# A change to a kernel

A Trainium2 kernel in Tile. Each change is traced through the code before it is run; then its result is given, and at the end why.

## The inputs

From the reference program:

~~~python
D_MODEL = 1024
BATCH = 1
SEQ = 512
DEPTH = 1
CHUNK = 64
MIX_WIDTH = D_MODEL
CONV_WIDTH = MIX_WIDTH // 2
CONV_HEADS = 8
CONV_K = 3
POOL_WIDTH = MIX_WIDTH - CONV_WIDTH
POOL_WINDOWS = (2, 4, 8, 16)
POOL_GROUPS = len(POOL_WINDOWS)
POOL_GW = POOL_WIDTH // POOL_GROUPS
IN_PROJ = 3 * CONV_WIDTH + POOL_WIDTH
N_GROUPS = 4
EXPERTS_PER_GROUP = 8
TOP_K_EXPERTS = 2
D_EXPERT = D_MODEL // 4
PLE_DIM = 256
LN_EPS = 1e-5
DEEPNORM_ALPHA = (2.0 * DEPTH) ** 0.25
DEEPNORM_BETA = (8.0 * DEPTH) ** -0.25
kernel_name = "hybrid_conv_pool_hmoe_deepnorm_block"
_drawn_inputs = setup_inputs
def setup_inputs(seed: int = 0) -> dict:
    key = jax.random.key(seed)
    ks = jax.random.split(key, 26)
    f32 = jnp.float32
    nrm = lambda k, shape, s: (jax.random.normal(k, shape, f32) * s)
    E = EXPERTS_PER_GROUP
    return {
        "x": nrm(ks[0], (BATCH, SEQ, D_MODEL), 1.0),
        "p": nrm(ks[1], (DEPTH, BATCH, SEQ, PLE_DIM), 1.0),
        "ln_in_g": 1.0 + nrm(ks[2], (D_MODEL,), 0.02),
        "ln_in_b": nrm(ks[3], (D_MODEL,), 0.02),
        "w_in": nrm(ks[4], (DEPTH, D_MODEL, IN_PROJ), D_MODEL ** -0.5),
        "conv_w": nrm(ks[5], (DEPTH, CONV_K, CONV_WIDTH), CONV_K ** -0.5),
        "conv_b": nrm(ks[6], (DEPTH, CONV_WIDTH), 0.02),
        "pool_w": nrm(ks[7], (DEPTH, POOL_GROUPS, POOL_GW, POOL_GW), POOL_GW ** -0.5),
        "pool_scale": 1.0 + nrm(ks[8], (DEPTH, POOL_WIDTH), 0.02),
        "w_out": nrm(ks[9], (DEPTH, MIX_WIDTH, D_MODEL), MIX_WIDTH ** -0.5 * DEEPNORM_BETA),
        "ln1_g": 1.0 + nrm(ks[10], (DEPTH, D_MODEL), 0.02),
        "ln1_b": nrm(ks[11], (DEPTH, D_MODEL), 0.02),
        "w_rg": nrm(ks[12], (DEPTH, D_MODEL, N_GROUPS), D_MODEL ** -0.5),
        "b_rg": nrm(ks[13], (DEPTH, N_GROUPS), 0.01),
        "w_re": nrm(ks[14], (DEPTH, N_GROUPS, D_MODEL, E), D_MODEL ** -0.5),
        "b_re": nrm(ks[15], (DEPTH, N_GROUPS, E), 0.01),
        "w_gate": nrm(ks[16], (DEPTH, N_GROUPS, E, D_MODEL, D_EXPERT), D_MODEL ** -0.5),
        "w_up": nrm(ks[17], (DEPTH, N_GROUPS, E, D_MODEL, D_EXPERT), D_MODEL ** -0.5),
        "w_down": nrm(ks[18], (DEPTH, N_GROUPS, E, D_EXPERT, D_MODEL), D_EXPERT ** -0.5 * DEEPNORM_BETA),
        "w_pg": nrm(ks[19], (DEPTH, D_MODEL, D_MODEL), D_MODEL ** -0.5),
        "b_pg": nrm(ks[20], (DEPTH, D_MODEL), 0.02),
        "w_ple": nrm(ks[21], (DEPTH, PLE_DIM, D_MODEL), PLE_DIM ** -0.5 * DEEPNORM_BETA),
        "ln2_g": 1.0 + nrm(ks[22], (DEPTH, D_MODEL), 0.02),
        "ln2_b": nrm(ks[23], (DEPTH, D_MODEL), 0.02),
    }
def setup_inputs(seed=0):
    import zlib
    import numpy as np
    out = dict(_drawn_inputs(seed))
    spreads = {}
    factors = {'conv_b': 5.587,
     'pool_scale': 6.178,
     'b_rg': 31.277,
     'b_re': 17.923,
     'b_pg': 29.514,
     'ln2_g': 8.036,
     'ln2_b': 8.24,
     'ln_in_b': 3.905}
    for name, (base, spread) in spreads.items():
        noise = np.random.default_rng([zlib.crc32(name.encode()), seed]).standard_normal(out[name].shape)
        drawn = base * np.exp(spread * noise) if base else spread * noise
        out[name] = __import__('jax').numpy.asarray(drawn.astype(out[name].dtype))
    for name, factor in factors.items():
        out[name] = (out[name] * factor).astype(out[name].dtype)
    return out
~~~

## The kernel

This version passes the check below. Parts that the changes do not touch are left out, as marked.

~~~python
import numpy as np
from contextlib import ExitStack
import concourse.bass as bass
import concourse.tile as tile
from concourse import mybir
from concourse.bass import ds
from concourse._compat import with_exitstack
F32 = mybir.dt.float32
F32R = mybir.dt.float32r
BF16 = mybir.dt.bfloat16
F16 = mybir.dt.float16
U32 = mybir.dt.uint32
I32 = mybir.dt.int32
AF = mybir.ActivationFunctionType
OP = mybir.AluOpType
AX = mybir.AxisListType
PSUM = bass.MemoryType.PSUM
DRAM = bass.MemoryType.DRAM
P = 128
T = 512
NC = T // P
D = 1024
KD = D // P
E = 32
EPG = 8
NG = 4
F = 256
CK = 3
WINDOWS = (2, 4, 8, 16)
ALPHA = 2.0 ** 0.25
EPS = 1e-5
NST = 4
SEQ = 'qhpqhpqpppp'
_Q = [tuple((18 + 4 * i + j, 32) for j in range(4)) for i in range(3)]
_H = [((4, 96), (30, 32)), ((5, 96), (31, 32))]
_P = [((6 + 2 * i, 64), (7 + 2 * i, 64)) for i in range(6)]
ORDER_S = [((0, 64), (1, 64)), ((2, 64), (3, 64))] + [{"q": _Q, "h": _H, "p": _P}[k].pop(0) for k in SEQ]
def _layout():
    slots, cap, g0 = [], {}, {}
    def slot(*lanes):
        s = len(slots)
        q, out = 0, []
        for r, w in lanes:
            cap[r], g0[r] = w, s * P + q
            while w:
                m = 64 if (w >= 64 and q % 64 == 0) else 32
                out.append((q, m, r))
                q += m
                w -= m
        slots.append(out)
    for lanes in ORDER_S:
        slot(*lanes)
    return slots, [cap[r] for r in range(E)], [g0[r] for r in range(E)]
SLOTS, CAP, G0 = _layout()
NS = len(SLOTS)
NOV = 8
# ... lines 57 to 64 left out
NPAR = _n
NPA = _c["lb"].stop
ROWS = ("ln_in_g", "ln_in_b", "ln1_g", "ln1_b", "ln2_g", "ln2_b", "b_pg")
BIG = 8192.0
# ... lines 69 to 83 left out
    key = np.array([2.0 ** 23 - 2.0 ** 16 * e if e < NST else 32 - e for e in range(E)])
# ... lines 85 to 90 left out
    rows = np.stack([f(k).reshape(-1) for k in ROWS])
# ... lines 92 to 113 left out
def block_kernel(ctx: ExitStack, tc: tile.TileContext, I, out):
    nc = tc.nc
    V, A, G, PE, SP = nc.vector, nc.scalar, nc.gpsimd, nc.tensor, nc.sync
    const = ctx.enter_context(tc.tile_pool(name="const", bufs=1))
    p1 = ctx.enter_context(tc.tile_pool(name="p1", bufs=1))
    small = ctx.enter_context(tc.tile_pool(name="small", bufs=1))
    ps = ctx.enter_context(tc.tile_pool(name="ps", bufs=1, space=PSUM))
    dram = ctx.enter_context(tc.tile_pool(name="dram", bufs=1, space=DRAM))
    ctx.enter_context(tc.manual_schedule())
    _pi = [0]
    banks = {"u": [0, 1, 2, 3], "t": [4, 5, 6, 7]}
    def pst(tag, nm="", shape=(P, 512), dt=F32):
        _pi[0] += 1
        banks[tag].append(banks[tag].pop(0))
        return ps.tile(list(shape), dt, tag=f"b{banks[tag][-1]}", name=f"{tag}{_pi[0]}_{nm}")
    def sm(nm, *shape, dt=F32, tag=None, bufs=1):
        return small.tile([P, *shape], dt, tag=tag or nm, bufs=bufs, name=nm)
    def s32(nm, *shape, dt=F32):
        return small.tile([E, *shape], dt, tag=nm, name=nm)
    def tmp(tag, bufs, shape, nm, dt=F32):
        return p1.tile(shape, dt, tag=tag, bufs=bufs, name=nm)
    par = const.tile([P, NPAR], F32, name="par")
    C = {k: par[:, v] for k, v in _c.items()}
    idn = C["ident"]
    tok = const.tile([P, NC, D], F32, name="tok")
    wrt = const.tile([P, KD, 40], F32, name="wrt")
    ob = const.tile([P, P], BF16, name="ob")
    ub = const.tile([P, P], BF16, name="ub")
    onr = const.tile([P, P], F32R, name="onr")
    onf = onr.bitcast(F32)
    eps_t = const.tile([P, 1], F32, name="eps_t")
    sgn = const.tile([P, 1], F32, name="sgn")
    h1d = dram.tile([1 + T, D], F32, name="h1d")
    SLOT = {}
    def mm3(o, lh, ll, rh, rl, start, stop):
        PE.matmul(o, lh, rh, start=start, stop=False)
        PE.matmul(o, lh, rl, start=False, stop=False)
        PE.matmul(o, ll, rh, start=False, stop=stop)
    stt_, mvt, rst, nmt = {}, {}, {}, {}
    def ln_part(key, src, h, n=2):
        if h == 0:
            stt_[key] = sm(f"st{key}", n, 6, tag=f"st{n}", bufs=4)
        V.bn_stats(stt_[key][:, h, :], src[:, h * (D // n):(h + 1) * (D // n)])
    def ln_var(key):
        mvt[key] = sm(f"mv{key}", 2, tag="mv", bufs=4)
        V.bn_aggr(mvt[key], stt_[key])
        rst[key] = sm(f"rs{key}", 1, tag="rs", bufs=4)
        A.activation(rst[key], mvt[key][:, 1:2], AF.Sqrt, bias=eps_t)
    def ln_rs(key):
        V.reciprocal(rst[key], rst[key])
    def ln_nm(key):
        nmt[key] = sm(f"nm{key}", 1, tag="nm", bufs=4)
        V.tensor_scalar(nmt[key], mvt[key][:, 0:1], rst[key], -1.0, OP.mult, OP.mult)
    raws, wsp = {}, {}
    def load_raw(n, parts=1):
        raws[n] = tmp(f"raw{n % 2}", 1, [P, 2, D], f"raw_{n}")
        if n < 8:
            src = I["win"][ORDER[n]]
        else:
            src = I["wout"][n - 8].rearrange("p (j k) n -> p j (k n)", j=2)
        for j in range(parts):
            js = slice(j * 2 // parts, (j + 1) * 2 // parts)
            SP.dma_start(raws[n][:, js, :], src[:, js, :])
    def split(n, js=(0, 1), eng=None, mid=None):
        if n not in wsp:
            if n < 10:
# ... lines 180 to 198 left out
    ORDER = [4, 2, 0, 6, 7, 5, 3, 1]
# ... lines 200 to 222 left out
    warm = sm("warm", 1)
# ... lines 224 to 233 left out
    def norm0(c):
        if c < 2:
            lo, hi = tok[:, c, 0:512], tok[:, c, 512:D]
            A.activation(lo, lo, AF.Identity, bias=nmt[c], scale=rst[c])
            G.tensor_scalar(hi, hi, rst[c], nmt[c], OP.mult, OP.add)
        else:
            G.tensor_scalar(tok[:, c, :], tok[:, c, :], rst[c], nmt[c], OP.mult, OP.add)
    def tr0(half):
        hps[half] = [pst("t", f"h{half}") for _ in range(4)]
        for c in range(2):
            for k in range(KD):
                PE.transpose(hps[half][k // 2][:, (k % 2) * 256 + c * P:(k % 2) * 256 + (c + 1) * P],
                             tok[:, 2 * half + c, k * P:(k + 1) * P], idn)
    fulls = {}
    def full0(half, kk):
        fulls[half, kk] = tmp(("cv", "ct")[kk % 2], 2, [P, 2, 256], f"full{half}{kk}")
        for i in range(2):
            src, dst = hps[half][kk][:, i * 256:(i + 1) * 256], fulls[half, kk][:, i, :]
            g, b = C["lg"][:, 2 * kk + i:2 * kk + i + 1], C["lb"][:, 2 * kk + i:2 * kk + i + 1]
            if i == 0:
                A.activation(dst, src, AF.Identity, bias=b, scale=g)
            else:
                V.tensor_scalar(dst, src, g, b, OP.mult, OP.add)
    def split0(half, kk):
        sl = slice(half * 256, half * 256 + 256)
        A.copy(hTh2[kk][:, :, sl], fulls[half, kk])
        (G if kk % 2 else V).tensor_sub(hTl2[kk][:, :, sl], fulls[half, kk], hTh2[kk][:, :, sl].bitcast(F32))
    ups = {}
    def umm(n, j, half, ks):
        if (n, j) not in ups:
            ups[n, j] = pst("u", f"u{n}{j}")
        o = ups[n, j]
        ns = slice(0, 512) if half is None else slice(half * 256, half * 256 + 256)
        h, l = wsp[n]
        for k in ks:
            kn = slice(k * P, (k + 1) * P)
            mm3(o[:, ns], h[j][:, kn], l[j][:, kn], hTh[k][:, ns], hTl[k][:, ns], k == 0, k == KD - 1)
# ... lines 271 to 322 left out
    yTl = [tmp(f"yl{i}", 1, [P, KD, 256], f"yTl{i}", F32R) for i in range(2)]
    def put_y(k, full):
        for i in range(2):
            f = full[:, i * 256:(i + 1) * 256]
            A.copy(yTh[i][:, k, :], f)
            V.tensor_sub(yTl[i][:, k, :], f, yTh[i][:, k, :].bitcast(F32))
# ... lines 329 to 346 left out
    def pool_b(g):
        o = pst("t", f"pw{g}")
        PE.matmul(o, poolw[:, g, :], pm[g], start=True, stop=True)
        fy.reverse()
        full = fy[0]
        V.tensor_scalar_mul(full, o, C["psc"][:, g:g + 1])
        put_y(4 + g, full)
# ... lines 354 to 377 left out
    def residual0():
        for j in range(2):
            A.mul(bc[:, j, :], bc[:, j, :], ALPHA)
        for c in range(NC):
            G.tensor_mul(tok[:, c, :], tok[:, c, :], bc[:, 0, :])
            G.tensor_add(tok[:, c, :], tok[:, c, :], bc[:, 1, :])
        bc1 = tmp("bc", 1, [P, 2, D], "bc1")
        for j in range(2):
            SP.dma_start(bc1[:, j, :], I["rows"][2 + j:3 + j].broadcast_to([P, D]))
        return bc1
    wrg, rbb = const.tile([P, KD, 40], F32, name="wrg"), const.tile([P, 40], F32, name="rbb")
    b1r = {}
    def router_prep(kk):
        for k in range(4 * kk, 4 * kk + 4):
            G.tensor_scalar(wrg[:, k, :], wrt[:, k, :], C["l1g"][:, k:k + 1], 0.0, OP.mult, OP.add)
        b1r[kk] = tmp("full", 2, [P, 4, 40], f"b1r{kk}")
        ks = slice(4 * kk, 4 * kk + 4)
        G.tensor_tensor(b1r[kk], wrt[:, ks, :], C["l1b"][:, ks].unsqueeze(2).broadcast_to([P, 4, 40]), OP.mult)
    def router_bias(kk):
        if kk == 0:
            b1r["p"] = pst("t", "rb")
        for k in range(4):
            PE.matmul(b1r["p"][:, 0:40], onf, b1r[kk][:, k, :], start=(kk + k == 0), stop=(kk == 1 and k == 3))
        if kk == 1:
            V.tensor_tensor(rbb, b1r["p"][:, 0:40], C["rb"], OP.add)
    ple = {}
    def ple_bias():
        raw, hi = tmp("vp", 1, [34, 512], "bpgr"), tmp("pm", 1, [34, 512], "bpgh", F32R)
        r = tmp("rw", 1, [34, 512], "bpg", F32R)
        for h in range(2):
            hs = slice(32 * h, 32 * h + 2)
            b, bh, one2 = raw[hs, :], hi[hs, :], idn[hs, 32 * h + 1:32 * h + 2]
            SP.dma_start(b, I["rows"][6:7, h * 512:(h + 1) * 512].broadcast_to([2, 512]))
            G.tensor_scalar(sgn[hs, :], one2, -2.0, 1.0, OP.mult, OP.add)
            G.tensor_copy(bh, b)
            G.tensor_scalar(b, b, one2, 0.0, OP.mult, OP.add)
            G.tensor_scalar(bh.bitcast(F32), bh.bitcast(F32), sgn[hs, :], 0.0, OP.mult, OP.add)
            G.tensor_add(r[hs, :], b, bh.bitcast(F32))
            ple["b", h] = r[hs, :]
    def ple_loads():
        ple["pT"] = [tmp(("vp", "pm")[k], 1, [P, T], f"pT{k}") for k in range(2)]
        for k in range(2):
            SP.dma_start(ple["pT"][k], I["pT"][:, k, :])
    def ple_loads2(j):
        ple["w", j] = tmp("sp", 2, [P, 2, 256], f"wple{j}")
        SP.dma_start(ple["w", j], I["wple"][j])
    pend = []
    for n in range(8):
        b = ORDER[n]
        for j in range(2):
            if n == 1:
                umm(n, j, 1, range(KD))
            elif n > 1:
                umm(n, j, None, range(KD))
            while pend and (n >= 6 or len(pend) > 1):
                pend.pop(0)()
            if j == 0 and n >= 1:
                split(n + 1, (0,))
                split(n + 1, (1,), G if n < 3 else V)
                load_raw(n + 3)
            u = ups[n, j]
            if b >= 6:
                g = 2 * (b - 6) + j
                pool_a(g, u)
                pend.append(lambda g=g: pool_b(g))
            else:
                conv_epi(b, 2 * (b % 2) + j, u)
        if n in (2, 4):
            router_prep(n // 2 - 1)
        if n == 2:
            bc1 = residual0()
        if n in (4, 6):
            router_bias(n // 2 - 2)
        if n == 5:
            ple_bias()
        if n == 7:
            ple_loads()
            ple_loads2(0)
            ple_loads2(1)
    pieces = [("pg", 0, 0)]
    for s, lanes in enumerate(SLOTS):
        rs = list(dict.fromkeys(r for _, _, r in lanes))
        for j in range(3):
            if s == NS - 1 and j in HALVES:
                pieces += [("half", r, j) for r in rs] + [("rest", r, j) for r in rs]
            else:
                pieces += [("x", r, j) for r in rs]
        if s in PG_AFTER:
            pieces.append(("pg", 1 + PG_AFTER.index(s), 0))
    free = ["ra0"]
    W = {}
    regs = {}
    clk, ready = {"pe": 0.0, "dma": -2.0}, {}
    def pump(n=99, eng=SP):
        while pieces and n and (free or pieces[0][0] == "rest"):
            n -= 1
            kind, r, j = pieces[0]
            if kind != "pg" and r >= NST and "eid" not in regs:
                return
            pieces.pop(0)
            if "eid" in regs:
                clk["dma"] = max(clk["dma"], clk["pe"] + 1.5) + (2.92 if kind in ("pg", "x") else 1.46)
            if kind == "rest":
                SP.dma_start(W["x", r, j][0][:, 1024:], I["wx"][ds(regs[r], 1), j, :, 1024:].rearrange("o p n -> p (o n)"))
                ready["x", r, j] = clk["dma"] + 2.0
                continue
            tag = free.pop(0)
            w = tmp(tag, 1, [P, 2048], f"w_{kind}{r}_{j}")
            if kind == "pg":
                eng.dma_start(w, I["wpg"][r])
            elif r < NST:
                eng.dma_start(w, I["wx"][r, j])
            else:
                if r not in regs:
                    regs[r] = SP.value_load(regs["eid"][r:r + 1, 0:1], min_val=0, max_val=E - 1)
                n_ = 2048 if kind == "x" else 1024
                SP.dma_start(w[:, 0:n_], I["wx"][ds(regs[r], 1), j, :, 0:n_].rearrange("o p n -> p (o n)"))
            key = (kind if kind == "pg" else "x", r, j)
            W[key] = (w, tag)
            ready[key] = clk["dma"] + 2.0
    bc2, ytags = [], []
    def done(*keys):
        for k in keys:
            tag = W.pop(k)[1]
            if tag == "bc" and len(pieces) < 16:
                bc2.append(tmp("bc", 1, [P, 2, D], "bc2"))
            elif k[0] == "x" and not ytags:
                ytags.append(tag)
            else:
                free.append(tag)
        pump()
    lrow = {}
    def last_load():
        for i, tag in enumerate(("vp", "pm", "sp", "sp")):
            lrow[i] = tmp(tag, 2 if tag == "sp" else 1, [1, 512], f"row2{i}")
            SP.dma_start(lrow[i], I["rows"][4 + i // 2:5 + i // 2, (i % 2) * 512:(i % 2) * 512 + 512])
    def last_rows():
        if not bc2:
            bc2.append(tmp("bc", 1, [P, 2, D], "bc2"))
        for i in range(4):
            G.partition_broadcast(bc2[0][:, i // 2, (i % 2) * 512:(i % 2) * 512 + 512], lrow[i])
    h1T = tmp("h1T", 1, [P, KD, T], "h1T")
    korder = [0, 1, 4, 5, 6, 7, 2, 3]
    def wout(c, j, mid=None):
        o = pst("u", f"o{c}{j}")
        h, l = wsp[8 + j]
        i, cs = c // 2, slice((c % 2) * P, (c % 2 + 1) * P)
        for n, k in enumerate(korder):
            if mid and n == 2:
                mid()
            kn = slice((k % 4) * 256, (k % 4 + 1) * 256)
            mm3(o[:, 0:256], yTh[i][:, k, cs], yTl[i][:, k, cs], h[k // 4][:, kn], l[k // 4][:, kn], n == 0, n == KD - 1)
        js = slice(j * 256, (j + 1) * 256)
        def add():
            V.tensor_add(tok[:, c, js], tok[:, c, js], o[:, 0:256])
            ln_part(f"1{c}", tok[:, c, :], j, 4)
        return add
    def ln1(c):
        key = f"1{c}"
        ln_var(key)
        ln_rs(key)
        for h in range(2):
            hs = slice(h * 512, (h + 1) * 512)
            V.tensor_scalar(tok[:, c, hs], tok[:, c, hs], mvt[key][:, 0:1], rst[key], OP.subtract, OP.mult)
    xnT = {}
    def tr1(c):
        for kk in range(2):
            pt = pst("t", f"tr{c}{kk}")
            for k in range(4):
                PE.transpose(pt[:, k * P:(k + 1) * P], tok[:, c, (4 * kk + k) * P:(4 * kk + k + 1) * P], idn)
            xnT[c, kk] = fy[kk].rearrange("p (k t) -> p k t", t=P)
            (A.copy if kk == 0 else V.tensor_copy)(xnT[c, kk], pt.rearrange("p (k t) -> p k t", t=P))
    def h1t(c):
        for k in range(KD):
            A.activation(h1T[:, k, c * P:(c + 1) * P], xnT[c, k // 4][:, k % 4, :], AF.Identity,
                         bias=C["l1b"][:, k:k + 1], scale=C["l1g"][:, k:k + 1])
    def affine1(c, eng=G):
        G.tensor_mul(tok[:, c, :], tok[:, c, :], bc1[:, 0, :])
        G.tensor_add(tok[:, c, :], tok[:, c, :], bc1[:, 1, :])
        eng.dma_start(h1d[1 + c * P:1 + (c + 1) * P, :], tok[:, c, :])
    def scale1(c):
        G.tensor_scalar(tok[:, c, :], tok[:, c, :], ALPHA, 0.0, OP.mult, OP.add)
    L = sm("L", NC, 40)
# ... lines 561 to 564 left out
    def router(c):
        rps[c] = pst("t", f"lg{c}")
        for k in range(KD):
            PE.matmul(rps[c][:, 0:40], xnT[c, k // 4][:, k % 4, :], wrg[:, k, :], start=(k == 0), stop=(k == KD - 1))
# ... lines 569 to 571 left out
        og, sel, es, oe = sm("og", NG), sm("sel", NG, EPG), sm("es", EPG), sm("oe", 2, EPG)
# ... lines 573 to 589 left out
        st = {}
        def emb(k):
            if k == 0:
                st["z"] = pst("u" if j == 0 and c >= 2 else "q", f"pg{j}{c}")
                if c % 2 == 0:
                    sgp[j] = tmp("ct", 2, [P, 2, 256], f"sgp{j}{c}")
                st["s"] = sgp[j][:, c % 2, :]
            PE.matmul(st["z"][:, 256:512], ple["pT"][k][:, cs], ple["w", j][:, k, :], start=(k == 0), stop=(k == 1))
# ... lines 598 to 605 left out
            def add():
                V.tensor_mul(st["s"], st["z"][:, 256:512], st["s"])
                G.tensor_add(tok[:, c, js], tok[:, c, js], st["s"])
# ... lines 609 to 619 left out
    def there():
        if not quanta:
            return False
        j = quanta[0][0]
        return j == 0 or (("pg", j, 0) in W and max(ready["pg", j, 0], ready.get(("w", j), 0)) < clk["pe"])
    def fill(n):
        while n > 0 and quanta and (n > 500 or there()):
            quanta.pop(0)[1]()
            clk["pe"] += 0.43
            n -= 1
    def fill_until(*keys):
        t, n = max(ready[k] for k in keys), 0
        while there() and clk["pe"] + 0.43 * LEAN < t and n < MAXF:
            fill(1)
            n += 1
        clk["pe"] = max(clk["pe"], t)
# ... lines 636 to 644 left out
    G.tensor_copy(ub, C["utri"])
# ... lines 646 to 660 left out
        add = wout(c, 3, (lambda: router(2)) if c == 3 else None)
# ... lines 662 to 722 left out
    def bcE(a):
        return a.unsqueeze(1).broadcast_to([P, NC, E])
# ... lines 725 to 728 left out
    def lists(gp, iotas, ns, nm, oq):
        V.tensor_tensor(gq.rearrange("p (i c) e -> p i c e", i=2), A12,
                        gp.unsqueeze(1).broadcast_to([P, 2, NC, E]), OP.mult)
        gi, si = sm("gi", 2 * NC, 1, dt=I32), sm("si", 2 * NC, 1, dt=I32)
        with nc.allow_low_precision(reason="whole numbers"):
            V.tensor_reduce(gi, gq, AX.X, OP.add)
        V.tensor_scalar(si, gi, 7, None, OP.arith_shift_right)
        V.tensor_scalar(gi, gi, 127, None, OP.bitwise_and)
        oq = oq.rearrange("p (a q) -> p a q", q=P)
        V.tensor_tensor(oq, C["iota"][:, 0:P].unsqueeze(1).broadcast_to([P, 2 * NC, P]),
                        gi.broadcast_to([P, 2 * NC, P]), OP.is_equal)
        osl = sm("osl", 2 * NC, ns, dt=F16, tag="osl")
        V.tensor_tensor(osl, iotas.unsqueeze(1).broadcast_to([P, 2 * NC, ns]),
                        si.broadcast_to([P, 2 * NC, ns]), OP.is_equal)
        r = sm("r0", 2, NC, ns, dt=F16)
        V.tensor_tensor(r, osl.rearrange("p (i c) s -> p i c s", i=2),
                        C["tok1"].unsqueeze(1).unsqueeze(3).broadcast_to([P, 2, NC, ns]), OP.mult)
        tp = pst("t", f"tab{nm}")
        for a in range(2 * NC):
            PE.matmul(tp[:, 0:ns], oq[:, a, :], r[:, a // NC, a % NC, :], start=(a == 0), stop=(a == 2 * NC - 1))
        idx, tkf = sm("idx" + nm, ns, dt=I32), sm("tkf" + nm, ns)
        V.tensor_copy(idx, tp[:, 0:ns])
        V.tensor_scalar(tkf, tp[:, 0:ns], -1.0, None, OP.add)
        return oq, osl, idx, tkf
    def slot_weights(oq, osl, ns, nm, ob_):
        tp = pst("t", f"wt{nm}")
        ob_ = ob_.rearrange("p (a q) -> p a q", q=P)
        V.tensor_copy(ob_, oq)
        for j in range(3):
            r3 = sm(f"r3{j}", 2 * NC, ns, dt=BF16, tag=f"r{(j + 1) % 3}")
            V.tensor_tensor(r3, osl, wparts[j].rearrange("p i c -> p (i c)").unsqueeze(2).broadcast_to(
                [P, 2 * NC, ns]), OP.mult)
            for a in range(2 * NC):
                PE.matmul(tp[:, 0:ns], ob_[:, a, :], r3[:, a, :], start=(j == 0 and a == 0),
                          stop=(j == 2 and a == 2 * NC - 1))
        wsl = sm("wsl" + nm, ns)
        V.tensor_copy(wsl, tp[:, 0:ns])
        return wsl
    xgs, xTs, gps, ohs, acts, aTs, ys = {}, {}, {}, {}, {}, {}, {}
    def gather(s, idx, i, dst=None):
        xgs[s] = tmp(f"x{s % 2}", 1, [P, D], f"xg{s}") if dst is None else dst
        clk["dma"] += 1.46
        G.indirect_dma_start(out=xgs[s], out_offset=None, in_=h1d,
                             in_offset=bass.IndirectOffsetOnAxis(ap=idx[:, i:i + 1], axis=0),
                             bounds_check=T, oob_is_err=False)
    def xtr(s, dst=None):
        xTs[s] = tmp("x2", 1, [P, KD, P], f"xT{s}") if dst is None else dst
        for kk in range(2):
            pt = pst("t", f"xt{s}{kk}")
            for k in range(4):
                PE.transpose(pt[:, k * P:(k + 1) * P], xgs[s][:, (4 * kk + k) * P:(4 * kk + k + 1) * P], idn)
            A.copy(xTs[s][:, 4 * kk:4 * kk + 4, :], pt.rearrange("p (k t) -> p k t", t=P))
    def gate_up(s, lanes, kh, mid=None):
        if kh == 0:
            gps[s] = pst("g" if s < NS else "q", f"gu{s}")
        g = gps[s]
        for k in range(4 * kh, 4 * kh + 4):
            if mid and k % 4 == 2:
                mid()
            for q, m, r in lanes:
                PE.matmul(g[q:q + m, :], xTs[s][:, k, q:q + m],
                          W["x", r, kh][0][:, (k % 4) * 512:(k % 4 + 1) * 512],
                          start=(k == 0), stop=(k == KD - 1), tile_position=(0, q))
        clk["pe"] += 3.45
        done(*[("x", r, kh) for r in dict.fromkeys(r for _, _, r in lanes)])
    def act(s, wsl, tkf, i, oh=None):
        g = gps[s]
        sa = tmp("ct", 2, [P, 2, F], f"sa{s}")
        A.activation(sa[:, 0, :], g[:, 0:F], AF.Sigmoid)
        V.tensor_mul(sa[:, 0, :], g[:, 0:F], sa[:, 0, :])
        V.scalar_tensor_tensor(sa[:, 1, :], g[:, F:2 * F], wsl[:, i:i + 1], sa[:, 0, :], OP.mult, OP.mult)
        acts[s] = sa
        ohs[s] = tmp("cv", 2, [P, T], f"oh{s}", F32R) if oh is None else oh
        V.tensor_scalar(ohs[s], C["iota"], tkf[:, i:i + 1], None, OP.is_equal)
    def atr(s):
        pt = pst("t", f"at{s}")
        for c in range(2):
            PE.transpose(pt[:, c * P:(c + 1) * P], acts[s][:, 1, c * P:(c + 1) * P], idn)
        aTs[s] = tmp("full", 2, [P, 2, P], f"aT{s}")
        A.copy(aTs[s], pt[:, 0:2 * P].rearrange("p (c t) -> p c t", t=P))
    def down(s, lanes, y2=None):
        if y2 is None:
            y2 = tmp(ytags[0] if s < NS - 1 else tl[2], 1, [P, 2, D], f"y{s}", F32R)
        yh, yl = y2[:, 0, :], y2[:, 1, :]
        if s == NS - 1:
            yp = [pst("t", f"y{s}{h}") for h in range(2)]
            order = [(0, 0), (0, 1), (1, 0), (1, 1)]
        else:
            yp = [pst("u", f"y{s}{h}") for h in range(2)]
            order = [(0, 0), (1, 0), (0, 1), (1, 1)]
        for c, h in order:
            hs = slice(h * 512, (h + 1) * 512)
            for q, m, r in lanes:
                PE.matmul(yp[h][q:q + m, :], aTs[s][:, c, q:q + m],
                          W["x", r, 2][0][:, c * D + h * 512:c * D + (h + 1) * 512],
                          start=(c == 0), stop=(c == 1), tile_position=(0, q))
            if c == 0:
                continue
            if s == NS - 1 and h == 1:
                add_rows(s, ZO[0], (0,))
                residual(ZO[2])
            A.copy(yh[:, hs], yp[h])
            V.tensor_sub(yl[:, hs], yp[h], yh[:, hs].bitcast(F32))
            ys[s] = (yh, yl)
        clk["pe"] += 3.6
        done(*[("x", r, 2) for r in dict.fromkeys(r for _, _, r in lanes)])
    def scatter(s, cs=range(NC), mid=None):
        yh, yl = ys[s]
        for c in cs:
            for h in range(2):
                if mid and h:
                    mid()
                hs = slice(h * 512, (h + 1) * 512)
                o = pst("u", f"sc{s}{c}{h}")
                PE.matmul(o, ohs[s][:, c * P:(c + 1) * P], yh[:, hs], start=True, stop=False)
                PE.matmul(o, ohs[s][:, c * P:(c + 1) * P], yl[:, hs], start=False, stop=True)
                V.tensor_add(tok[:, c, hs], tok[:, c, hs], o)
            clk["pe"] += 0.88
    eid = s32("eid", 1, dt=I32)
    G.tensor_copy(eid, ef)
    A.copy(warm[0:E, :], ef)
    pump(99, A)
    regs["eid"] = eid
    pump(PUMPS[2])
    oq, osl, idx, tkf = lists(gp, C["iota"][:, 0:NS], NS, "m", oqm)
    gather(0, idx, 0)
    gather(1, idx, 1)
    pump()
    scale1(2)
    scale1(3)
    gx, wt, dd, dn = sm("gx", NC, NG), sm("wt", 2, NC), sm("dd", NC, 1), sm("dn", NC, 1)
    gsum = sm("gsum", NC, 1)
    V.tensor_tensor(gx, L[:, :, 0:NG], mg[:, :, 0:1].broadcast_to([P, NC, NG]), OP.subtract)
    V.tensor_tensor(dd, me[:, :, 1:2], me[:, :, 0:1], OP.subtract)
    A.activation(gx, gx, AF.Exp)
    A.activation(dd, dd, AF.Exp)
    V.tensor_reduce(gsum, gx, AX.X, OP.add)
    V.reciprocal(gsum, gsum)
    V.tensor_scalar(dn, dd, 1.0, None, OP.add)
# ... lines 868 to 870 left out
    V.tensor_tensor(wt[:, 1, :].unsqueeze(2), dd, dn, OP.mult)
    wparts = [sm(f"wp{j}", 2, NC, dt=BF16) for j in range(3)]
    for j in range(3):
        V.tensor_copy(wparts[j], wt)
        if j < 2:
            V.tensor_tensor(wt, wt, wparts[j], OP.subtract)
    fill(FILL[5])
    xtr(0)
    wsl = slot_weights(oq, osl, NS, "m", oqb)
    for add in hold[1:]:
        add()
    hold.clear()
    free.append("mx")
    pump()
    gate_up(0, SLOTS[0], 0)
    fill(len(quanta) - 3 * 10 * NC)
    gate_up(0, SLOTS[0], 1)
    ov, ui, u = s32("ov", 1), s32("ui", 1, dt=I32), s32("u", 1, dt=BF16)
    nov_t = small.tile([1, 1], I32, tag="nov", name="nov")
    def units():
        capp, capb = pst("t", "cap"), s32("capb", 1, dt=BF16)
        V.tensor_copy(capb, C["capcol"][0:E, :])
        PE.matmul(capp[0:E, 0:1], roT, capb, start=True, stop=True)
        V.tensor_tensor(ov, cnt, capp[0:E, 0:1], OP.subtract)
        V.tensor_scalar(ui, ov, 0.0, 31.0, OP.max, OP.add)
        V.tensor_scalar(ui, ui, 5, None, OP.arith_shift_right)
        V.tensor_copy(u, ui)
    def units_sum():
        nvp = pst("t", "nov")
        PE.matmul(nvp[0:1, 0:1], u, ob[0:E, 0:1], start=True, stop=True)
        V.tensor_copy(nov_t, nvp[0:1, 0:1])
    def overflow():
        nov = nc.values_load(nov_t[0:1, 0:1], min_val=0, max_val=E)
        with tc.If(nov > 0):
            ocp, orp, eop = pst("t", "offc"), pst("t", "offr"), pst("u", "eov")
            scr = tmp("h1T", 1, [P, 2048], "scr")
            oho = tmp("rw", 1, [P, T], "oho", F32R)
            y2o = tmp(free.pop(0), 1, [P, 2, D], "y2o", F32R)
            fa, fb = scr[:, 0:512], scr[0:E, 512:640].bitcast(BF16)
            base, go = fa[:, 0:E], fa[:, P:P + NC * E].rearrange("p (c e) -> p c e", e=E)
            ur, om, om2 = fb[:, 0:P], fb[:, P:P + E], fb[:, P + E:P + 2 * E]
            off, offe, ec = s32("off", 1), s32("offe", 1), s32("ec", 1, dt=BF16)
            PE.matmul(ocp[0:E, 0:1], ub[0:E, 0:E], u, start=True, stop=True)
            V.tensor_copy(off, ocp[0:E, 0:1])
            V.tensor_tensor(offe, off, u, OP.add)
            V.tensor_scalar(om, C["iota"][0:E, 0:E], off, None, OP.is_ge)
            V.tensor_scalar(om2, C["iota"][0:E, 0:E], offe, None, OP.is_lt)
            V.tensor_tensor(om, om, om2, OP.mult)
            V.tensor_copy(ec, C["ecol"][0:E, :])
            PE.matmul(eop[0:E, 0:1], om, ec, start=True, stop=True)
            eov = s32("eov", 1, dt=I32)
            V.tensor_copy(eov, eop[0:E, 0:1])
            V.tensor_copy(ur, u.broadcast_to([E, P]))
            PE.matmul(orp[:, 0:E], ur, ub[0:E, 0:E], start=True, stop=True)
            V.scalar_tensor_tensor(base, orp[:, 0:E], 32.0, ends, OP.mult, OP.subtract)
            V.tensor_scalar(go, gp, BIG, 2.0 * BIG, OP.is_lt, OP.mult)
            V.tensor_tensor(go, go, gp, OP.add)
            V.tensor_tensor(go, go, bcE(base), OP.add)
            V.tensor_scalar(go, go, -BIG, None, OP.add)
            oqo, oslo, idxo, tkfo = lists(go, C["iota"][:, 0:NOV], NOV, "o", scr[:, 1024:1536].bitcast(F16))
            wslo = slot_weights(oqo, oslo, NOV, "o", scr[:, 1536:2048].bitcast(BF16))
            def quad(j):
                s = NS + j
                lanes = [(32 * l, 32, ("v", j, l)) for l in range(4)]
                ev = [SP.value_load(eov[4 * j + l:4 * j + l + 1, 0:1], min_val=0, max_val=E - 1) for l in range(4)]
                def load(i):
                    for l in range(4):
                        tag = free.pop(0)
                        w = tmp(tag, 1, [P, 2048], f"w_v{j}{l}_{i}")
                        SP.dma_start(w, I["wx"][ds(ev[l], 1), i].rearrange("o p n -> p (o n)"))
                        W["x", ("v", j, l), i] = (w, tag)
                gather(s, idxo, j, tmp(f"x{(NS - 2) % 2}", 1, [P, D], f"xg{s}"))
                xtr(s, scr[:, 0:D].rearrange("p (k t) -> p k t", t=P))
                for kh in range(2):
                    load(kh)
                    gate_up(s, lanes, kh)
                act(s, wslo, tkfo, j, oho)
                atr(s)
                load(2)
                down(s, lanes, y2o)
                scatter(s)
                if j + 1 < NOV:
                    with tc.If(nov > 4 * (j + 1)):
                        quad(j + 1)
            quad(0)
    zs, tsp = {}, {}
    def split_tok(c, eng):
        hs, ls = tsp["h"][:, c, :], tsp["l", c // 2][:, c % 2, :]
        A.copy(hs, tok[:, c, :])
        eng.tensor_sub(ls, tok[:, c, :], hs.bitcast(F32))
        tsp[c] = (hs, ls)
    def zadd(c, h, lhs, rows, last=False):
        first = (c, h) not in zs
        if first:
            zs[c, h] = pst("z", f"z{c}{h}")
        for i in range(2):
            PE.matmul(zs[c, h], lhs, rows[i][:, h * 512:(h + 1) * 512], start=first and i == 0, stop=last and i == 1)
    def residual(c, hs=(0, 1)):
        for h in hs:
            zadd(c, h, tsp["id"], tsp[c])
    def add_rows(s, c, hs=(0, 1)):
        for h in hs:
            zadd(c, h, ohs[s][:, c * P:(c + 1) * P], ys[s], s == NS - 1)
    def end_mid():
        add_rows(NS - 2, ZO[0])
        add_rows(NS - 2, ZO[1])
    clk["pe"] = 8.0
    for s in range(NS):
        lanes = SLOTS[s]
        rs = list(dict.fromkeys(r for _, _, r in lanes))
        end = s == NS - 1
        if end:
            fill(999)
            last_load()
            tl = [free.pop(0) for _ in range(3)]
            overflow()
            banks["z"] = [6, 7, 3, 1, 2, 0]
            tsp["id"] = tmp("full", 2, [P, P], "idr", F32R)
            A.copy(tsp["id"], idn)
            tsp["h"] = tmp("h1T", 1, [P, NC, D], "tokh", F32R)
            for i in range(2):
                tsp["l", i] = tmp(tl[i], 1, [P, 2, D], f"tokl{i}", F32R)
            for i, eng in enumerate((V, G, G, V)):
                split_tok(ZO[i], eng)
            last_rows()
        if s:
            fill_until(*[("x", r, 0) for r in rs])
            gate_up(s, lanes, 0)
            if not end:
                scatter(s - 1, (0, 1))
            else:
                residual(ZO[0])
            fill_until(*[("x", r, 1) for r in rs])
            gate_up(s, lanes, 1, end_mid if end else None)
        act(s, wsl, tkf, s)
        if s + 2 < NS:
            gather(s + 2, idx, s + 2)
        if end:
            residual(ZO[1])
            add_rows(s - 1, ZO[2], (0,))
            atr(s)
            add_rows(s - 1, ZO[2], (1,))
        else:
            xtr(s + 1)
            if s:
                scatter(s - 1, (2,))
            else:
                fill(FILL0)
            atr(s)
            clk["pe"] += 1.2
            if s:
                scatter(s - 1, (3,), lambda: fill(MIDF))
        fill(FILLS[s])
        if s == 1:
            units()
        if s == 2:
            units_sum()
        fill_until(*[("x", r, 2) for r in rs])
        down(s, lanes)
    bc2 = bc2[0]
    def last_stats(c, h):
        key = f"2{c}"
        if h == 0:
            stt_[key] = sm(f"st{key}", 2, 6, tag="st2", bufs=4)
        V.bn_stats(stt_[key][:, h, :], zs[c, h])
    def last_norm(c):
        for h in range(2):
            lo, hi = h * 512, min(h * 512 + 512, POOL[c])
            if lo < hi:
                if h == 0:
                    ln_nm(f"2{c}")
                t = tok[:, c, lo:hi]
                A.activation(t, zs[c, h][:, 0:hi - lo], AF.Identity, bias=nmt[f"2{c}"], scale=rst[f"2{c}"])
                G.tensor_mul(t, t, bc2[:, 0, lo:hi])
        if POOL[c]:
            t = tok[:, c, 0:POOL[c]]
            G.tensor_add(t, t, bc2[:, 1, 0:POOL[c]])
    def affine_a(c):
        for h in range(2):
            lo, hi = max(h * 512, POOL[c]), h * 512 + 512
            if lo < hi:
                V.scalar_tensor_tensor(tok[:, c, lo:hi], zs[c, h][:, lo - h * 512:], mvt[f"2{c}"][:, 0:1],
                                       bc2[:, 0, lo:hi], OP.subtract, OP.mult)
    def affine_b(c):
        if POOL[c] < D:
            if not POOL[c]:
                ln_rs(f"2{c}")
            for lo, hi in ((POOL[c], D),) if c != ZO[3] else ((0, 640), (640, D)):
                t = tok[:, c, lo:hi]
                V.scalar_tensor_tensor(t, t, rst[f"2{c}"], bc2[:, 1, lo:hi], OP.mult, OP.add)
    s = NS - 1
    add_rows(s, ZO[0], (1,))
    add_rows(s, ZO[1])
    add_rows(s, ZO[2])
    banks["z"] = list(banks["t"])
    for h in range(2):
        residual(ZO[3], (h,))
        add_rows(s - 1, ZO[3], (h,))
        add_rows(s, ZO[3], (h,))
    late = []
    for c in ZO:
        last_stats(c, 0)
        for f in late:
            f()
        last_stats(c, 1)
        ln_var(f"2{c}")
        late = [lambda c=c: ln_rs(f"2{c}"), lambda c=c: last_norm(c)] if POOL[c] else []
    last = [c for c in ZO if POOL[c] < D]
    for i, c in enumerate(last):
        affine_a(c)
        if i == 0:
            for f in late:
                f()
        if i:
            affine_b(last[i - 1])
    affine_b(last[-1])
    for c, lo, hi in STORES:
        SP.dma_start(out[c * P:(c + 1) * P, lo:hi], tok[:, c, lo:hi])
MIDF = 4
WLAG = 2.0
HALVES = (0, 1, 2)
PG_AFTER = (2, 4, 6)
WARM = 56
PUMPS = (4, 2, 1)
FILL = (7, 4, 7, 0, 10, 12)
FILL0 = 4
FILLS = [2] * 13
LEAN = 1.0
MAXF = 10
ZO = (2, 0, 3, 1)
POOL = (0, 0, 1024, 640)
STORES = ((2, 0, D), (0, 0, D), (3, 0, 640), (3, 640, D), (1, 0, 640), (1, 640, D))
def kernel(**inputs):
    import concourse.bacc as _bacc
    from concourse.bass_utils import run_bass_kernel_spmd as _run
    nc = _bacc.Bacc("TRN2", target_bir_lowering=False, num_devices=1)
    arrays = {k + "_in": np.ascontiguousarray(v) for k, v in _host(inputs).items()}
    I = {k[:-3]: nc.dram_tensor(k, v.shape, mybir.dt.from_np(v.dtype), kind="ExternalInput").ap()
         for k, v in arrays.items()}
    out = nc.dram_tensor("out_dram", (T, D), F32, kind="ExternalOutput").ap()
    with tile.TileContext(nc) as tc:
        block_kernel(tc, I, out)
    r = _run(nc, [arrays], core_ids=[0])
    return r.results[0]["out_dram"].reshape(1, T, D)
~~~

## The check

Each version is built for the chip and then run in the instruction-level simulator with its race detector on. The run must end, and the outputs must be finite and agree with the reference within bounds. A version can fail by a data race, a semaphore race, a deadlock, NaN or inf, wrong values, a read of memory that it has not written, or a refusal by the build. The simulator fills memory that was never written with NaN and refuses most reads of bytes that still belong to an earlier tile. Tile gives a tile its slot at its first write; tiles of one tag take their slots in the order in which the code first writes them, while other ready work may be reordered; a deadlock over slots is found when the kernel is built.

## Change 1, to the kernel above

~~~diff
--- before.py
+++ after.py
@@ -465,11 +465,12 @@
         if s in PG_AFTER:
             pieces.append(("pg", 1 + PG_AFTER.index(s), 0))
     free = ["ra0"]
+    keep = [0]
     W = {}
     regs = {}
     clk, ready = {"pe": 0.0, "dma": -2.0}, {}
     def pump(n=99, eng=SP):
-        while pieces and n and (free or pieces[0][0] == "rest"):
+        while pieces and n and (len(free) > keep[0] or pieces[0][0] == "rest"):
             n -= 1
             kind, r, j = pieces[0]
             if kind != "pg" and r >= NST and "eid" not in regs:
@@ -795,6 +796,8 @@
         g = gps[s]
         sa = tmp("ct", 2, [P, 2, F], f"sa{s}")
         A.activation(sa[:, 0, :], g[:, 0:F], AF.Sigmoid)
+        if s == NS - 1:
+            A.activation(warm, eps_t, AF.Sqrt)
         V.tensor_mul(sa[:, 0, :], g[:, 0:F], sa[:, 0, :])
         V.scalar_tensor_tensor(sa[:, 1, :], g[:, F:2 * F], wsl[:, i:i + 1], sa[:, 0, :], OP.mult, OP.mult)
         acts[s] = sa
@@ -807,16 +810,13 @@
         aTs[s] = tmp("full", 2, [P, 2, P], f"aT{s}")
         A.copy(aTs[s], pt[:, 0:2 * P].rearrange("p (c t) -> p c t", t=P))
     def down(s, lanes, y2=None):
-        if y2 is None:
-            y2 = tmp(ytags[0] if s < NS - 1 else tl[2], 1, [P, 2, D], f"y{s}", F32R)
-        yh, yl = y2[:, 0, :], y2[:, 1, :]
         if s == NS - 1:
-            yp = [pst("t", f"y{s}{h}") for h in range(2)]
-            order = [(0, 0), (0, 1), (1, 0), (1, 1)]
+            y2 = ys[s] = tmp(tl[2], 1, [P, 2, 512], f"y{s}")
         else:
-            yp = [pst("u", f"y{s}{h}") for h in range(2)]
-            order = [(0, 0), (1, 0), (0, 1), (1, 1)]
-        for c, h in order:
+            y2 = tmp(ytags[0], 1, [P, 2, D], f"y{s}", F32R) if y2 is None else y2
+            yh, yl = y2[:, 0, :], y2[:, 1, :]
+        yp = [pst("u", f"y{s}{h}") for h in range(2)]
+        for c, h in ((0, 0), (0, 1), (1, 0), (1, 1)) if s == NS - 1 else ((0, 0), (1, 0), (0, 1), (1, 1)):
             hs = slice(h * 512, (h + 1) * 512)
             for q, m, r in lanes:
                 PE.matmul(yp[h][q:q + m, :], aTs[s][:, c, q:q + m],
@@ -824,9 +824,9 @@
                           start=(c == 0), stop=(c == 1), tile_position=(0, q))
             if c == 0:
                 continue
-            if s == NS - 1 and h == 1:
-                add_rows(s, ZO[0], (0,))
-                residual(ZO[2])
+            if s == NS - 1:
+                (V.tensor_copy if h else A.copy)(y2[:, h, :], yp[h])
+                continue
             A.copy(yh[:, hs], yp[h])
             V.tensor_sub(yl[:, hs], yp[h], yh[:, hs].bitcast(F32))
             ys[s] = (yh, yl)
@@ -953,63 +953,81 @@
                     with tc.If(nov > 4 * (j + 1)):
                         quad(j + 1)
             quad(0)
-    zs, tsp = {}, {}
+    tsp, sel, zr = {}, {}, []
     def split_tok(c, eng):
         hs, ls = tsp["h"][:, c, :], tsp["l", c // 2][:, c % 2, :]
         A.copy(hs, tok[:, c, :])
         eng.tensor_sub(ls, tok[:, c, :], hs.bitcast(F32))
         tsp[c] = (hs, ls)
-    def zadd(c, h, lhs, rows, last=False):
-        first = (c, h) not in zs
-        if first:
-            zs[c, h] = pst("z", f"z{c}{h}")
-        for i in range(2):
-            PE.matmul(zs[c, h], lhs, rows[i][:, h * 512:(h + 1) * 512], start=first and i == 0, stop=last and i == 1)
-    def residual(c, hs=(0, 1)):
-        for h in hs:
-            zadd(c, h, tsp["id"], tsp[c])
-    def add_rows(s, c, hs=(0, 1)):
-        for h in hs:
-            zadd(c, h, ohs[s][:, c * P:(c + 1) * P], ys[s], s == NS - 1)
-    def end_mid():
-        add_rows(NS - 2, ZO[0])
-        add_rows(NS - 2, ZO[1])
+    def selectors():
+        s = NS - 1
+        tc_ = tmp("ct", 2, [P, P], "tkc")
+        V.tensor_copy(tc_, tkf[:, s:s + 1].broadcast_to([P, P]))
+        pt = pst("t", "tkr")[:, 0:P]
+        PE.transpose(pt, tc_, idn)
+        sr, sf = tmp("x1", 1, [P, NC + 1, P], "sel", F32R), tmp("cv", 2, [P, P], "self")
+        V.tensor_scalar(sf, pt, tkf[:, s:s + 1], None, OP.is_equal)
+        for c in range(NC):
+            V.tensor_scalar(sr[:, c, :], pt, 1.0, C["tok1"][:, c:c + 1], OP.add, OP.is_equal)
+        V.tensor_scalar(sr[:, NC, :], pt, tkf[:, s - 1:s], None, OP.is_equal)
+        sel.update({c: sr[:, c, :] for c in range(NC)}, prev=sr[:, NC, :], own=sf)
+        drop, neg, to = sm("drop", 1), sm("neg", 1), sm("to", 1, dt=I32)
+        tu = tmp("ct", 2, [P, P], "tu")
+        V.tensor_tensor(tu, sf, C["utri"], OP.mult)
+        V.tensor_reduce(drop, tu, AX.X, OP.add)
+        V.tensor_scalar(neg, tkf[:, s:s + 1], 0.0, None, OP.is_lt)
+        V.tensor_tensor(drop, drop, neg, OP.add)
+        V.tensor_scalar(drop, drop, 1.0, BIG, OP.min, OP.mult)
+        V.tensor_tensor(to, drop, tkf[:, s:s + 1], OP.add)
+        sel["to"] = to
+    def take_rows(c):
+        for h in range(2):
+            for i in range(2):
+                PE.matmul(zr[h], sel[c], tsp[c][i][:, h * 512:(h + 1) * 512], start=(c == 0 and i == 0), stop=False)
+    def take_prev():
+        for h in range(2):
+            for i in range(2):
+                PE.matmul(zr[h], sel["prev"], ys[NS - 2][i][:, h * 512:(h + 1) * 512], start=False, stop=False)
+    def take_own(h):
+        PE.matmul(zr[h], sel["own"], ys[NS - 1][:, h, :], start=False, stop=True)
     clk["pe"] = 8.0
     for s in range(NS):
         lanes = SLOTS[s]
         rs = list(dict.fromkeys(r for _, _, r in lanes))
         end = s == NS - 1
-        if end:
+        if s == NS - 4:
+            keep[0] = 8
+        if s == NS - 2:
             fill(999)
-            last_load()
             tl = [free.pop(0) for _ in range(3)]
             overflow()
-            banks["z"] = [6, 7, 3, 1, 2, 0]
-            tsp["id"] = tmp("full", 2, [P, P], "idr", F32R)
-            A.copy(tsp["id"], idn)
-            tsp["h"] = tmp("h1T", 1, [P, NC, D], "tokh", F32R)
-            for i in range(2):
-                tsp["l", i] = tmp(tl[i], 1, [P, 2, D], f"tokl{i}", F32R)
-            for i, eng in enumerate((V, G, G, V)):
-                split_tok(ZO[i], eng)
+            keep[0] = 0
+            pump()
+            last_load()
             last_rows()
+            selectors()
+        if end:
+            zr += [pst("q", f"zr{h}") for h in range(2)]
         if s:
             fill_until(*[("x", r, 0) for r in rs])
             gate_up(s, lanes, 0)
             if not end:
                 scatter(s - 1, (0, 1))
             else:
-                residual(ZO[0])
+                for c in range(NC):
+                    take_rows(c)
+                scatter(s - 1, (0,))
             fill_until(*[("x", r, 1) for r in rs])
-            gate_up(s, lanes, 1, end_mid if end else None)
+            gate_up(s, lanes, 1, (lambda: scatter(NS - 2, (1,))) if end else None)
+        if end:
+            scatter(s - 1, (2,))
         act(s, wsl, tkf, s)
         if s + 2 < NS:
             gather(s + 2, idx, s + 2)
         if end:
-            residual(ZO[1])
-            add_rows(s - 1, ZO[2], (0,))
+            scatter(s - 1, (3,))
             atr(s)
-            add_rows(s - 1, ZO[2], (1,))
+            take_prev()
         else:
             xtr(s + 1)
             if s:
@@ -1020,6 +1038,12 @@
             clk["pe"] += 1.2
             if s:
                 scatter(s - 1, (3,), lambda: fill(MIDF))
+        if s == NS - 2:
+            tsp["h"] = tmp("h1T", 1, [P, NC, D], "tokh", F32R)
+            for i in range(2):
+                tsp["l", i] = tmp(tl[i], 1, [P, 2, D], f"tokl{i}", F32R)
+            for c, eng in enumerate((G, V, G, V)):
+                split_tok(c, eng)
         fill(FILLS[s])
         if s == 1:
             units()
@@ -1027,65 +1051,36 @@
             units_sum()
         fill_until(*[("x", r, 2) for r in rs])
         down(s, lanes)
+    for h in range(2):
+        take_own(h)
     bc2 = bc2[0]
-    def last_stats(c, h):
+    def stats(key, src):
+        for h in range(2):
+            ln_part(key, src, h) if not isinstance(src, list) else None
+    def affine(key, dst, src, lo, hi):
+        V.scalar_tensor_tensor(dst, src, mvt[key][:, 0:1], bc2[:, 0, lo:hi], OP.subtract, OP.mult)
+    for c in range(NC):
         key = f"2{c}"
-        if h == 0:
-            stt_[key] = sm(f"st{key}", 2, 6, tag="st2", bufs=4)
-        V.bn_stats(stt_[key][:, h, :], zs[c, h])
-    def last_norm(c):
         for h in range(2):
-            lo, hi = h * 512, min(h * 512 + 512, POOL[c])
-            if lo < hi:
-                if h == 0:
-                    ln_nm(f"2{c}")
-                t = tok[:, c, lo:hi]
-                A.activation(t, zs[c, h][:, 0:hi - lo], AF.Identity, bias=nmt[f"2{c}"], scale=rst[f"2{c}"])
-                G.tensor_mul(t, t, bc2[:, 0, lo:hi])
-        if POOL[c]:
-            t = tok[:, c, 0:POOL[c]]
-            G.tensor_add(t, t, bc2[:, 1, 0:POOL[c]])
-    def affine_a(c):
-        for h in range(2):
-            lo, hi = max(h * 512, POOL[c]), h * 512 + 512
-            if lo < hi:
-                V.scalar_tensor_tensor(tok[:, c, lo:hi], zs[c, h][:, lo - h * 512:], mvt[f"2{c}"][:, 0:1],
-                                       bc2[:, 0, lo:hi], OP.subtract, OP.mult)
-    def affine_b(c):
-        if POOL[c] < D:
-            if not POOL[c]:
-                ln_rs(f"2{c}")
-            for lo, hi in ((POOL[c], D),) if c != ZO[3] else ((0, 640), (640, D)):
-                t = tok[:, c, lo:hi]
-                V.scalar_tensor_tensor(t, t, rst[f"2{c}"], bc2[:, 1, lo:hi], OP.mult, OP.add)
-    s = NS - 1
-    add_rows(s, ZO[0], (1,))
-    add_rows(s, ZO[1])
-    add_rows(s, ZO[2])
-    banks["z"] = list(banks["t"])
+            ln_part(key, tok[:, c, :], h)
+        ln_var(key)
+        V.scalar_tensor_tensor(tok[:, c, :], tok[:, c, :], mvt[key][:, 0:1], bc2[:, 0, :], OP.subtract, OP.mult)
+        ln_rs(key)
+        V.scalar_tensor_tensor(tok[:, c, :], tok[:, c, :], rst[key], bc2[:, 1, :], OP.mult, OP.add)
+        SP.dma_start(out[c * P:(c + 1) * P, :], tok[:, c, :])
+    key = "2r"
+    stt_[key] = sm("st2r", 2, 6)
     for h in range(2):
-        residual(ZO[3], (h,))
-        add_rows(s - 1, ZO[3], (h,))
-        add_rows(s, ZO[3], (h,))
-    late = []
-    for c in ZO:
-        last_stats(c, 0)
-        for f in late:
-            f()
-        last_stats(c, 1)
-        ln_var(f"2{c}")
-        late = [lambda c=c: ln_rs(f"2{c}"), lambda c=c: last_norm(c)] if POOL[c] else []
-    last = [c for c in ZO if POOL[c] < D]
-    for i, c in enumerate(last):
-        affine_a(c)
-        if i == 0:
-            for f in late:
-                f()
-        if i:
-            affine_b(last[i - 1])
-    affine_b(last[-1])
-    for c, lo, hi in STORES:
-        SP.dma_start(out[c * P:(c + 1) * P, lo:hi], tok[:, c, lo:hi])
+        V.bn_stats(stt_[key][:, h, :], zr[h])
+    ln_var(key)
+    row = tmp("x0", 1, [P, D], "row")
+    for h in range(2):
+        t = row[:, h * 512:(h + 1) * 512]
+        V.scalar_tensor_tensor(t, zr[h], mvt[key][:, 0:1], bc2[:, 0, h * 512:(h + 1) * 512], OP.subtract, OP.mult)
+    ln_rs(key)
+    V.scalar_tensor_tensor(row, row, rst[key], bc2[:, 1, :], OP.mult, OP.add)
+    G.indirect_dma_start(out=out, out_offset=bass.IndirectOffsetOnAxis(ap=sel["to"][:, 0:1], axis=0),
+                         in_=row, in_offset=None, bounds_check=T - 1, oob_is_err=False)
 MIDF = 4
 WLAG = 2.0
 HALVES = (0, 1, 2)
@@ -1098,8 +1093,9 @@
 LEAN = 1.0
 MAXF = 10
 ZO = (2, 0, 3, 1)
-POOL = (0, 0, 1024, 640)
-STORES = ((2, 0, D), (0, 0, D), (3, 0, 640), (3, 640, D), (1, 0, 640), (1, 640, D))
+POOL = (0, 640, 1024, 0)
+VP = {0: ((0, D),), 3: ((0, 512), (512, D)), 1: ((640, D),)}
+STORES = ((0, 0, D), (2, 0, D), (3, 0, 512), (3, 512, D), (1, 640, D), (1, 0, 640))
 def kernel(**inputs):
     import concourse.bacc as _bacc
     from concourse.bass_utils import run_bass_kernel_spmd as _run
~~~

### Trace

**Step 1. Hunks in order.**
- `keep = [0]`; `pump` now needs `len(free) > keep[0]`, or a "rest" piece at the head.
- `act`: a Sqrt on `warm` for slot NS-1 (Scalar engine).
- `down`: slot NS-1 gives an F32 `y12` [P,2,512] on tag `tl[2]`; `yp` is always on the "u" banks; `add_rows`/`residual` are gone.
- `zadd`, `residual`, `add_rows` and `end_mid` are removed. `selectors`, `take_rows`, `take_prev` and `take_own` are added (tags ct, x1, cv; a "t" bank; small drop/neg/to).
- Main loop: `keep` is 8 from s = NS-4. Overflow, rows and selectors move to s = NS-2. `zr` takes two "q" banks. `scatter(NS-2)` is spread over the last slot. `tok` is split at the end of s = NS-2.
- Tail: LayerNorm and store of all chunks, then LayerNorm of `zr` into `row` (tag x0) and an indirect store to `out`. Constants change.

**Step 2. Slot count and pump.** `ORDER_S` has 2 + 11 = 13 entries, so NS = 13 and keep applies from s = 9. The last four slots are "p", with 6 weights each. In overflow, the pops are 3 for `tl`, 1 for `y2o` and 4 for `load(0)`, which is 8 in total. Does `done` inside `tc.If` issue main loads? At most 4 tags are free there, and 4 > 8 is false. A "rest" head is not left waiting, because the `pump()` that takes the halves continues with it. Afterwards `keep[0] = 0; pump()` goes on with what is left, as far as free tags allow. The full starting tag list is in left-out lines, so no exact total can be formed.

**Step 3. Arithmetic of the selectors.** `pt[p,q] = tkf[q]`.
- `sr[:,c,:]` compares tkf[q]+1 with `tok1[p,c]`, the form needed for lhsT.
- "prev" compares with `tkf[:, s-1]`, the rows of slot 11.
- "own" sums duplicate rows of one token. `sf*utri` drops all but the last duplicate, given that `utri` is strictly upper; overflow's `offe = off + u` uses it as an exclusive prefix.
- Padding rows get +8192 and fall outside `bounds_check=T - 1`.

`tsp` is taken after `scatter(10,(3,))`, and overflow has already been added to `tok`. The values are consistent.

**Step 4. Tags x0, x1, h1T.** `xg11` (x1) was read by `xtr(11)` at s = 10. Overflow's gather uses x1 before `sel` takes it. `sel` is 5·128·4 = 2560 bytes, below 4 KiB. `row` takes x0 after `xtr(12)` has read `xg12`. `scr` on h1T ends before `tokh`. No conflict in these.

**Step 5. PSUM lists.** The "q" and "g" lists are set in left-out lines. The earlier version constrains them.
- It held `z` tiles on 6, 7, 3, 1, 2, 0 until the end.
- It wrote 6 and 7 between the two halves of `gate_up(12)`, and 3 and 1 inside the second half. The "g" tile was live throughout, so g is none of 6, 7, 3, 1.
- `yp` had both "t" halves open while all six z banks were held, so t supplies 4 and 5.
- That leaves g in {0, 2}. The natural reading is t = [4,5], q = [6,7], g = [0] and u = [1,2,3], with 0 placed last in z because it frees at `act`.

With two q banks, `zr0` and `zr1` coexist. With a single one, `zr1` could never start. Either way, if the lists are disjoint, u has at most three banks while q has two.

**Step 6. Tag "cv", bufs 2.** Already in use: `ohs[s] = tmp("cv", 2, ...)`. `act(s)` writes it while `ohs[s-1]` is still needed by the later `scatter(s-1,(2,))` and `(3,)`. So both slots were already needed each trip.

The new line is `tmp("cv", 2, [P, P], "self")`, written at the start of s = 11. Its last reader is `take_own`, after the whole loop. Slots at that point:
- slot A: `ohs[10]`, read by `scatter(10, ...)` during s = 11;
- slot B: `self` (`ohs[9]` is finished), held until the end.

**Step 7. Trip s = 11 by hand.** The code order is:
- `gate_up(11,0)`; `scatter(10,(0,1))`; `gate_up(11,1)`;
- `act(11)`, whose last Vector instruction is the first write of `ohs[11]`;
- `xtr(12)`; `scatter(10,(2,))`; `atr(11)`; `scatter(10,(3,))`.

`ohs[11]` has no slot until `ohs[10]` is released, which follows the matmuls of `scatter(10,(3,))` h = 1. The Vector queue stops at that `is_equal`. Under `tc.manual_schedule()`, the `V.tensor_add(tok...)` of chunks 2 and 3 stand behind it; the Trainium skill's PSUM page calls the Vector queue strict FIFO.

Does PE reach the release without Vector?
- `xtr(12)` needs only Scalar copies.
- `atr(11)` needs `acts[11]`, written before the stop.
- (2,h0), (2,h1) and (3,h0) take three u banks, freed by adds that precede `act`.
- (3,h1) needs a fourth u tile: the bank of (2,h0), freed only by its `V.tensor_add`, behind the stopped write.

So PE waits for Vector's add, Vector waits for the cv slot, and the slot waits for PE. Four u banks would let it through, but step 5 leaves three.

**Step 8. Can another order save it?** The add of chunk 2 is ready work that a free scheduler could hoist. The kernel enters `manual_schedule`, so the written order is the one expected to be kept.

**Step 9. Trip s = 12.** `act(12)` again writes `ohs[12]` before `scatter(11,(3,))`, with `self` still live. Only two u tiles follow and the earlier adds precede `act`, so this place passes. Only s = 11 closes a cycle.

**Step 10. Remaining places.**
- `take_own` is an fp32×fp32 matmul ending the group in each zr bank, with start only at c = 0, i = 0 per bank.
- The indirect store overlaps the chunk stores in `out`. Tile tracks write-after-write, so no unordered pair is visible.
- `to` is int32 from a Vector `tensor_tensor`, the same kind of conversion as `idx`.

**Step 11. Forecast.** The values are sound on paper. The one structural fault is the `self` tile, which permanently takes one of two "cv" slots, so that at s = 11 the Vector write of `ohs[11]` waits on a PE matmul that itself waits on a later Vector add. A slot deadlock found at build is expected. The remaining doubt is the unseen bank lists and whether the order is strictly kept.

Verdict before the run: it deadlocks (chance of passing: 24 in 100).

### Result

The version deadlocked.

~~~text
DeadlockException: Deadlock detected!
Tile oh11_5274 (needed by I-5275, InstTensorScalarPtr from kernel.py::805) is waiting for a slot of tag 'cv' of pool 'p1' (bufs=2); all of that tag's slots are held by oh10_3618, self_5215.
Tile u360_sc1031_5306 (needed by I-5307, InstMatmult from kernel.py::843) is waiting for a slot of tag 'b1' of pool 'ps' (bufs=1); all of that tag's slots are held by u356_sc1020_5289.
If the tiles on a line above must be live at the same time, raise bufs= for their tag or give some of them another tag.
  line 1107, in kernel: with tile.TileContext(nc) as tc:
~~~

## Trying a fix

Steps 6 and 7 found this fault. The message shows it: `oh11` waits for tag 'cv' (bufs=2), held by `oh10` and `self`, while `u360_sc1031` waits for 'b1', held by `u356_sc1020`. The repair can take the long-lived `self` off 'cv'; the `sel` tile's x1 slot has room.

~~~diff
--- before.py
+++ after.py
@@ -966,6 +966,7 @@
         pt = pst("t", "tkr")[:, 0:P]
         PE.transpose(pt, tc_, idn)
-        sr, sf = tmp("x1", 1, [P, NC + 1, P], "sel", F32R), tmp("cv", 2, [P, P], "self")
-        V.tensor_scalar(sf, pt, tkf[:, s:s + 1], None, OP.is_equal)
+        sr = tmp("x1", 1, [P, NC + 2, P], "sel", F32R)
+        sf = sr[:, NC + 1, :].bitcast(F32)
+        V.tensor_scalar(sr[:, NC + 1, :], pt, tkf[:, s:s + 1], None, OP.is_equal)
         for c in range(NC):
             V.tensor_scalar(sr[:, c, :], pt, 1.0, C["tok1"][:, c:c + 1], OP.add, OP.is_equal)
~~~

With `self` inside `sel`, `ohs[9]` has released the second cv slot, so `ohs[11]` can be written while `ohs[10]` lives. `sel` grows to 6·128·4 = 3072 bytes, below the 4096 of x1, which no later tile uses. The selector is 0 or 1, exact in F32R, and is read through an F32 view. What remains is a second fault behind this one: weight tags in left-out lists, the mixed matmul group in `zr`, or the indirect store. Chance of passing: 73 in 100.

The patched version passed the check.

The pass confirms that moving `self` off `cv` ends the deadlock, and that F32R selectors read through an F32 view serve in both places. The patch cures the fault. It adds no wait and gives up no part of the change; x1 only stays occupied until `take_own`. `act` still writes `ohs[12]`, which nothing reads, so that write could be dropped. Whether overflow ran is not shown, and the patched version was not run on a chip.

## Why change 1 failed

The deciding rule is the code's `bufs=2` for `cv`, together with the written order that `manual_schedule` keeps: a tile's first write waits for a slot, and everything queued behind it on that engine waits too. The kernel before the change has the same act-before-scatter order, but there `cv` held only `ohs[s-1]` and `ohs[s]` at that write, so the two slots were enough.

On a chip. The build stops while the instructions are being ordered, so no program exists and nothing reaches a chip.

The trace in hindsight. Steps 6 and 7 decided it. Step 5 rested on left-out bank lists; the result settles that u has three banks there, since u356, u357 and u359 come before u360 returns to `b1`. Step 8 expected written order to be kept, and the deadlock fits that. Step 2 could form no free-tag total, and step 3 took `utri` as strictly upper, because both depend on unseen lines; the passing run fits enough tags and that `utri`, but does not prove the latter for overflowing inputs. Step 9's view of s = 12 with `self` still on `cv` was not run, since the patched version takes it off. No second fault showed once the first was cured.

To carry over. When a change puts a long-lived tile on a tag whose slots a loop already rotates through, count that tag's live tiles at each later first write. Then follow whether the release needs, directly or through other engines, anything that an instruction queued behind that write must supply; here it was a PSUM bank.
